# Two-layer convolution and bidirectional state-space mixer block with MLP

A Trainium2 kernel in Tile, and a series of changes to it. Each change is traced through the code, then its result is given.

The kernel runs two layers over 256 context and 512 latent tokens; each layer has a mixer (gated depthwise convolution plus a bidirectional chunked scan), an output projection and a squared-ReLU MLP. Operands are split into a float32r part and a remainder, and TensorE multiplies them in the three passes of `PASSES` into PSUM tiles. The PSUM pools psA (4 slots), psB (3) and psM (1) fill the eight banks. The start block builds the first projections in `head` chunk by chunk, with TensorE's order fixed by `tc.manual_schedule`. Afterwards convolution taps wait in `bg` and scan steps in `side`, and `tick()` emits some of both between projections. Semaphores and slot waits are derived from which instruction touches which tile.

## The inputs

The reference program's inputs, by name, type and shape:

~~~text
x: float32 [1, 512, 1024]
c: float32 [1, 1024]
ctx: float32 [1, 256, 1024]
c_ctx: float32 [1024]
w_mod: float32 [2, 1024, 6144]
b_mod: float32 [2, 6144]
w_in: float32 [2, 1024, 4112]
conv_w: float32 [2, 31, 512]
conv_b: float32 [2, 512]
conv_ln_g: float32 [2, 512]
conv_ln_b: float32 [2, 512]
ssm_conv_w: float32 [2, 5, 2048]
ssm_conv_b: float32 [2, 2048]
dt_bias: float32 [2, 2, 16]
a_log: float32 [2, 2, 16]
d_skip: float32 [2, 2, 16]
ssm_norm_w: float32 [2, 1024]
w_out: float32 [2, 1536, 1024]
ln1_g: float32 [2, 1024]
ln1_b: float32 [2, 1024]
w1: float32 [2, 1024, 4096]
w2: float32 [2, 4096, 1024]
ln2_g: float32 [2, 1024]
ln2_b: float32 [2, 1024]
~~~

## The kernel

This version passes the check below. Parts that the changes do not touch are left out, as marked.

~~~python
from collections import deque
import concourse.bass as bass
import concourse.tile as tile
from concourse import mybir
from concourse._compat import with_exitstack
F32 = mybir.dt.float32
F32R = mybir.dt.float32r
I32 = mybir.dt.int32
AF = mybir.ActivationFunctionType
ALU = mybir.AluOpType
PSUM = bass.MemoryType.PSUM
DRAM = bass.MemoryType.DRAM
DM = 1024
NL = 512
NCX = 256
GRID = 64
KCONV = 31
ALPHA = 4.0 ** 0.25
EPS = 1e-5
DEPTH = 2
CW, CLG, CLB, SW, SB, CB, NW, L1G, L1B, L2G, L2B = 0, 124, 128, 132, 212, 228, 232, 240, 248, 256, 264
MB = 272
NPV = 288
HALVED = 228
GZB, XBB, YB, EB, TB, FXB, FBB, XDB, B0B, RAWB = 4, 6, 4, 3, 2, 2, 3, 2, 2, 2
BGR = 4
SQV = (1, 2, 3)
TAILV = 1
BGP = 100
GSUB = 1
DSUB = "SS"
ZLATE = (0, 1, 2, 3)
CNS = ('aa', 'aa')
CNFRONT = 0
CNP = 100
FOLD = 1
FILLO = 0
FILLM = 4
SIDE = 5
FILL = (2, 4)
LOOK = (2, 2)
GO = 3
GC = 2
BGF = (0, 0)
FSPL = (0, 0, 512, 1024)
FSTEP = 512
FORD = 1
FG = 0
SWB = 3
DTK = (5, 7)
UAT = 2
PAT = 8
SPR = 100
H0F = 1
MLAG = (0, 3)
MPRI = 0
LRES = 5
RB = 5
LATE = (0, 0, 0, 0, 0)
RGATE = 9
RBEG = 6
XSIL = ((), ())
ZSIL = ((), ())
XPO = ()
WPRI = -100
CRP = 100
OPAIRS = ((4, 6, 0, 2, 8, 10), (4, 6, 8, 0, 2, 10))
SEQF = ["s0d0", "s1d1", "o0s2", "o1d2", "r0s3", "s4d3", "t0o2d4", "o3d5", "r1o4", "o5t1", "r2", "t2"]
SEQL = ["s0", "s1d2", "s2", "s3d3", "s4", "o2d4", "o3d5", "r1o4", "o5t1", "r2", "t2"]
@with_exitstack
def block(ctx, tc, a):
    nc = tc.nc
    V, S, G, T, Q = nc.vector, nc.scalar, nc.gpsimd, nc.tensor, nc.sync
    MUL, ADD, SUB = ALU.mult, ALU.add, ALU.subtract
    const = ctx.enter_context(tc.tile_pool(name="const", bufs=1))
    small = ctx.enter_context(tc.tile_pool(name="small", bufs=2))
    rawp = ctx.enter_context(tc.tile_pool(name="rawp", bufs=RAWB))
    splp = ctx.enter_context(tc.tile_pool(name="splp", bufs=3))
    hp = ctx.enter_context(tc.tile_pool(name="hp", bufs=1))
    cap = ctx.enter_context(tc.tile_pool(name="cap", bufs=1))
    dr = ctx.enter_context(tc.tile_pool(name="dr", bufs=1, space=DRAM))
    psA = ctx.enter_context(tc.tile_pool(name="psA", bufs=4, space=PSUM))
    psB = ctx.enter_context(tc.tile_pool(name="psB", bufs=3, space=PSUM))
    psM = ctx.enter_context(tc.tile_pool(name="psM", bufs=1, space=PSUM))
    def pa():
        return psA.tile([128, 512], F32, tag="A", name="pa")
    CNB = [{"a": pa, "b": lambda: pb(), "m": lambda: psM.tile([128, 512], F32, tag="M", name="pc")}[x] for x in "".join(CNS)]
    def pb():
        return psB.tile([128, 512], F32, tag="B", name="pb")
    cst = const.tile([128, 656], F32, name="cst")
    ident, triU, triL, ones, mean_m = (cst[:, i * 128:(i + 1) * 128] for i in range(5))
    sel = cst[:, 640:656]
    pv = const.tile([128, DEPTH, NPV], F32, name="pv")
    pr = const.tile([128, DEPTH, 3, 32], F32, name="pr")
    cst2 = const.tile([128, 8, 32], F32, name="cst2")
    modT = const.tile([128, DEPTH, 3, 2, 16], F32, name="modT")
    dsum = const.tile([128, DEPTH, 16], F32, name="dsum")
    wdt = const.tile([128, DEPTH, 8, 32], F32, name="wdt")
    nhalf = const.tile([128, 8], F32, name="nhalf")
    G.memset(nhalf, -0.5)
    cc = const.tile([128, 8, 2], F32, name="cc")
    Q.dma_start(cc, a["cc"])
    cth = const.tile([128, 8, 2], F32, name="cth")
# ... lines 104 to 107 left out
    def parameters():
        Q.dma_start(cst[:, 0:640], a["consts"][:, 0:640])
        Q.dma_start(pr, a["pr"][None].to_broadcast([128, DEPTH, 3, 32]))
        V.tensor_scalar(pv[:, :, 0:HALVED], pv[:, :, 0:HALVED], 0.5, None, op0=MUL)
        S.activation(pr[:, :, 1, :], pr[:, :, 1, :], AF.Exp)
        V.tensor_scalar(pr[:, :, 1, :], pr[:, :, 1, :], -1.0, None, op0=MUL)
        V.tensor_tensor(dsum, pr[:, :, 2, 0:16], pr[:, :, 2, 16:32], op=ADD)
    grow = dr.tile([DEPTH, 2, 2, DM], F32, name="grow")
    mod_ps = {}
    def mod_load(l, part, kt):
        c0 = part * 2048
        raw = splp.tile([128, 2048], F32, tag="spl", name="mraw")
        Q.dma_start(raw, a["w_mod"][l, kt * 128:(kt + 1) * 128, c0:c0 + 2048])
        return raw
    def mod_step(l, part, kt, raw=None):
# ... lines 123 to 125 left out
        if kt == 0:
            mod_ps[l, part] = psM.tile([128, 512], F32, tag="M", name="pm")
# ... lines 128 to 133 left out
        ms = small.tile([128, 512], F32, tag="misc", name="ms")
        bias = small.tile([128, 512], F32, tag="misc", name="bias")
# ... lines 136 to 154 left out
    clock = {"t": 0, "bg": BGR, "fill": 1}
    def later(lag, fn, group=None):
        side.append((clock["t"] + lag, fn, group))
    def tick(mod_ok=True):
        clock["t"] += 1
        n = 2 if len(side) > SIDE else 1
        while n and side and side[0][0] <= clock["t"]:
            side.popleft()[1]()
            n -= 1
        if bg:
            p = tc.cur_priority
            tc.cur_priority = p + BGP
            for _ in range(clock["bg"]):
                if bg:
                    bg.popleft()()
            tc.cur_priority = p
        if mod_wait and mod_wait[0][0] <= clock["t"]:
            mod_step(*mod_wait.popleft()[1])
        if mod_ok and fill and clock["t"] % clock["fill"] == 0:
            f = fill.popleft()
            lag = MLAG[state["x"] is not None]
            if lag:
                mod_wait.append((clock["t"] + lag, (*f, ahead(MPRI, mod_load, *f))))
            else:
                mod_step(*f)
    def mod_rest():
        while mod_wait:
            mod_step(*mod_wait.popleft()[1])
        while fill:
            mod_step(*fill.popleft())
    def flush(group=None):
        while bg and group is None:
            bg.popleft()()
        while side and (group is None or any(x[2] == group for x in side)):
            side.popleft()[1]()
    def modvec(l, which, r, lng, lnb):
        sh = modT[:, l, 0, r, 0:8] if which == 0 else modT[:, l, 1, r, 8:16]
        sc = modT[:, l, 0, r, 8:16] if which == 0 else modT[:, l, 2, r, 0:8]
        A = small.tile([128, 8], F32, tag="mvA", name="mvA", bufs=4)
        B = small.tile([128, 8], F32, tag="mvB", name="mvB", bufs=4)
# ... lines 195 to 201 left out
        nB = small.tile([128, 8], F32, tag="mvN", name="mvN", bufs=4)
        V.tensor_scalar(nB, B, -1.0, None, op0=MUL)
        return A, B, nB
    def ahead(n, fn, *args):
        p = tc.cur_priority
        tc.cur_priority = p - n
        r = fn(*args)
        tc.cur_priority = p
        return r
# ... lines 211 to 228 left out
    def sub_engine(u, i):
        if u[0] in ("in", "z"):
            return G if i % GSUB == 0 else V
        if u[0] == "out":
            return G if plan.index(u) % GO == 0 and not ostate["late"] else V
        return V
    ostate = {"late": True, "n": 0}
    def emit_unit():
        i = state["next"]
        u = plan[i]
        if u[0] == "out" and state["hid"] is not None and i % 2:
            raw = state["hid"].tile([128, 1024], F32, tag="raw", name="raw", bufs=2)
        else:
            raw = rawp.tile([128, 1024], F32, tag="raw", name="raw")
# ... lines 243 to 250 left out
        if state["x"] is not None and state["n"] % 4 == 0:
            s = state["x"].tile([128, 2, 1024], F32R, tag="splx", name="splx")
        else:
            s = splp.tile([128, 2, 1024], F32R, tag="spl", name="spl")
# ... lines 255 to 258 left out
    def weight(u, look=None):
        if look is None:
            look = LOOK[state["x"] is not None]
        i = state["used"]
        assert plan[i] == u, (plan[i], u)
        while state["next"] < min(len(plan), i + 1 + look):
            ahead(WPRI, emit_unit)
        state["used"] += 1
        return ready.pop(i)
    PASSES = ((0, 0), (0, 1), (1, 0))
    def rsqrt(v, n, tag):
        y = small.tile([128, max(n, 2)], F32, tag=tag + "y", name="rsy")[:, 0:n]
        G.tensor_tensor(y, v, nhalf[:, 0:n], op=ALU.pow)
        return y
    def split_h(Hd, kt, t0, n, src, A, B, tmp, E=V, j=None, nB=None):
        j = kt if j is None else j
        hi = Hd[:, kt, 0, t0:t0 + n]
        S.activation(hi, src, AF.Identity, bias=B[:, j:j + 1], scale=A[:, j:j + 1])
        if nB is None:
            V.tensor_scalar(tmp, src, A[:, j:j + 1], B[:, j:j + 1], op0=MUL, op1=ADD)
            E.tensor_tensor(Hd[:, kt, 1, t0:t0 + n], tmp, hi.bitcast(F32), op=SUB)
        else:
            S.activation(tmp, hi.bitcast(F32), AF.Identity, bias=nB[:, j:j + 1])
            V.scalar_tensor_tensor(Hd[:, kt, 1, t0:t0 + n], src, A[:, j:j + 1], tmp, op0=MUL, op1=SUB)
    def col_matmul(ps, n, w, H):
        for kt in range(8):
            for i, (x, y) in enumerate(PASSES):
                T.matmul(ps[:, :n], lhsT=w[:, x, kt * 128:(kt + 1) * 128], rhs=H[:, kt, y, :],
                         start=(kt == 0 and i == 0), stop=(kt == 7 and i == 2))
    ccat = dr.tile([8, 128, NCX], F32, name="ccat")
    NT = NCX + NL
    NCH = NT // 128
    def dt_products(l, ps, n, H, half=None):
        for i in range(4) if half is None else (2 * half, 2 * half + 1):
            for j in range(4):
                kt = 4 * (i // 2) + j
                T.matmul(ps[32 * j:32 * j + 32, :n], lhsT=wdt[:, l, kt], rhs=H[:, kt, i % 2, :].bitcast(F32),
                         start=(i == 0), stop=(i == 3), tile_position=(0, 32 * j))
    def mixer(l, full, Hc, Hl, m1, m2, head=None):
# ... lines 298 to 302 left out
        catc = cap.tile([128, 4 * NT + 8 * NL], F32, tag="CA", name="cat")
        conf_acc = catc[:, 0:4 * NT].rearrange("p (m t) -> p m t", m=4)
        cat_y = catc[:, 4 * NT:].rearrange("p (k t) -> p k t", k=8)
        def st(nm):
            return small.tile([128, 2, NCH, 16], F32, tag="d_" + nm, name="d_" + nm, bufs=1)
        D = {}
        def dt_unit():
            w = NCH * 16
            dtT = m2.tile([128, NT], F32, tag="t", name="dtT", bufs=TB)
# ... lines 312 to 318 left out
            def heads():
# ... lines 320 to 346 left out
                D.update(dt=dt, qs=qs, dA=u)
            def sums():
                dA = D["dA"]
                cps = pb()
                T.matmul(cps[:, 0:w], lhsT=triU, rhs=dA[:, 0].rearrange("p c h -> p (c h)"), start=True, stop=True)
                T.matmul(cps[:, w:2 * w], lhsT=triL, rhs=dA[:, 1].rearrange("p c h -> p (c h)"), start=True, stop=True)
                for d in range(2):
                    T.matmul(cps[:, (2 + d) * w:(3 + d) * w], lhsT=ones, rhs=dA[:, d].rearrange("p c h -> p (c h)"),
                             start=True, stop=True)
                csv = cps[:, 0:2 * w].rearrange("p (d c h) -> p d c h", d=2, c=NCH)
                tov = cps[:, 2 * w:4 * w].rearrange("p (d c h) -> p d c h", d=2, c=NCH)
# ... lines 358 to 364 left out
                for c in range(NCH):
                    S.activation(cdec[:, 1, (1 if c < 2 else 7) - c], tov[:, 1, c], AF.Exp)
                V.tensor_tensor(dte, dte, D["dt"], op=MUL)
                ecs = st("ecs")
                S.activation(ecs, cs, AF.Exp)
                D.update(cs=cs, dte=dte, cdec=cdec, ecs=ecs)
            def rows():
                scr = dr.tile([2, 16, NT], F32, name=f"cs_{l}")
                for d in range(2):
                    cT = m2.tile([128, NT], F32, tag="t", name="cT", bufs=TB)
                    for c0, c1 in ((0, 3), (3, 6)):
                        tp = pb()
                        for c in range(c0, c1):
                            T.transpose(tp[0:16, (c - c0) * 128:(c - c0 + 1) * 128], D["cs"][:, d, c, :], ident)
                        S.copy(cT[0:16, c0 * 128:c1 * 128], tp[0:16, 0:(c1 - c0) * 128])
                    Q.dma_start(scr[d], cT[0:16, :])
                D["scr"] = scr
            heads()
            sums()
            rows()
            tick()
        R = 12 if full else 8
        vps = []
        for _ in range(2):
            vp = m1.tile([128, R, GRID + KCONV - 1], F32, tag="vp", name="vp", bufs=2)
            G.memset(vp, 0.0)
            vps.append(vp)
        accs = [conf_acc[:, m, n_lo:NT] for m in range(4)]
        def conf(m, done=None):
            done_ = m == 0 and head is not None
            if done_:
                pA = head["A"]
            else:
                wA = weight(("in", l, m))
                pA = []
                for H, t0, n in segs:
                    ps = pa()
                    col_matmul(ps, n, wA, H)
                    pA.append(ps)
                tick()
                wG = weight(("in", l, 4 + m))
            t = m2.tile([128, NT], F32, tag="t", name="t", bufs=TB)
            for q, (H, t0, n) in enumerate(segs):
                if done_:
                    ps = head["G"][q]
                else:
                    ps = pa()
                    col_matmul(ps, n, wG, H)
                S.activation(t[:, t0:t0 + n], ps[:, :n], AF.Tanh, scale=0.5)
            while len(bg) > KCONV:
                bg.popleft()()
            vp = vps[m % 2]
            if full:
                for r in range(4):
                    lo, hi = max(0, 64 * r - 15), min(NCX, 64 * r + 79)
                    V.scalar_tensor_tensor(vp[:, r, 15 + lo - 64 * r:15 + hi - 64 * r], t[:, lo:hi], 1.0,
                                           pA[0][:, lo:hi], op0=ADD, op1=MUL)
            V.scalar_tensor_tensor(vp[:, R - 8:, 15:15 + GRID], t[:, NCX:].rearrange("p (r w) -> p r w", w=GRID), 1.0,
                                   pA[-1].rearrange("p (r w) -> p r w", w=GRID), op0=ADD, op1=MUL)
            cw = pv[:, l, CW + m * KCONV:CW + (m + 1) * KCONV]
            o = accs[m].rearrange("p (r w) -> p r w", w=GRID)
            run = {"o": o}
            def tap(j):
                if j == 0:
                    if not full:
                        pc = psM.tile([128, 512], F32, tag="M", name="pc")
                        run["o"] = pc.rearrange("p (r w) -> p r w", w=GRID)
                    V.tensor_scalar(run["o"], vp[:, :, 0:GRID], cw[:, 0:1], pv[:, l, CB + m:CB + m + 1], op0=MUL,
                                    op1=ADD)
                else:
                    V.scalar_tensor_tensor(o if j == KCONV - 1 else run["o"], vp[:, :, j:j + GRID], cw[:, j:j + 1],
                                           run["o"], op0=MUL, op1=ADD)
            for j in range(KCONV):
                bg.append(lambda j=j: tap(j))
            if done is not None:
                bg.append(done)
            tick()
        def conf_norm():
            X = {}
            spans = ([(0, NCX)] if full else []) + [(NCX, NL)]
            ch = range(c_out, NCH)
            def centre():
                for t0, n in spans:
                    ps = CNB[2 * l]()
                    for m in range(4):
                        T.matmul(ps[:, :n], lhsT=mean_m, rhs=conf_acc[:, m, t0:t0 + n], start=(m == 0), stop=(m == 3))
                    for m in range(4):
                        V.tensor_tensor(conf_acc[:, m, t0:t0 + n], conf_acc[:, m, t0:t0 + n], ps[:, :n], op=SUB)
            def variance():
                pv_ = CNB[2 * l + 1]()
                for m in range(4):
                    sq = m2.tile([128, NT], F32, tag="t", name="sq", bufs=TB)
                    S.activation(sq[:, n_lo:], accs[m], AF.Square)
                    for c in ch:
                        T.matmul(pv_[:, m * 12 + 2 * c:m * 12 + 2 * c + 2], lhsT=sq[:, c * 128:(c + 1) * 128],
                                 rhs=mean_m[:, 0:2], start=True, stop=True)
                var = small.tile([128, NCH], F32, tag="cvar", name="cvar", bufs=1)
                if not full:
                    V.memset(var, 1.0)
                V.tensor_reduce(var[:, c_out:],
                                pv_[:, 0:48].rearrange("p (m c t) -> p c t m", m=4, t=2)[:, c_out:, 0, :],
                                axis=mybir.AxisListType.X, op=ADD)
                V.tensor_scalar(var, var, EPS, None, op0=ADD)
                X["y"] = rsqrt(var, NCH, "cr")
            def apply():
                prs = []
                for t0, n in spans:
                    ps = CNB[2 * l]()
                    for c in range(t0 // 128, (t0 + n) // 128):
                        o = c * 128 - t0
                        T.matmul(ps[:, o:o + 128], lhsT=X["y"][:, c:c + 1].to_broadcast([128, 128]), rhs=ident,
                                 start=True, stop=True)
                    prs.append((ps, t0, n))
                for m in range(4):
                    for ps, t0, n in prs:
# ... lines 480 to 482 left out
                    t = m2.tile([128, NT], F32, tag="t", name="t", bufs=TB)
                    S.activation(t[:, n_lo:], accs[m], AF.Tanh)
                    V.scalar_tensor_tensor(accs[m], t[:, n_lo:], 1.0, accs[m], op0=ADD, op1=MUL)
            q = [(clock["t"], f, None) for f in (centre, variance, apply)]
            if CNFRONT == 2:
                def low(f):
                    p = tc.cur_priority
                    tc.cur_priority = p + CNP
                    f()
                    tc.cur_priority = p
                side.extendleft((clock["t"], lambda f=f: low(f), None) for f in (apply, variance, centre))
            elif CNFRONT == 3:
                bg.extend((centre, variance, apply))
# ... lines 496 to 499 left out
        def xbc_tile(kt, parts, f):
            wt = weight(("in", l, 8 + kt))
            w = pv[:, l, SW + kt * 5:SW + kt * 5 + 5]
            for H, t0, n in parts:
                ps = pa()
                col_matmul(ps, n, wt, H)
                S.activation(f[:, t0:t0 + n], ps[:, :n], AF.Identity, bias=pv[:, l, SB + kt:SB + kt + 1],
                             scale=w[:, 2:3])
# ... lines 508 to 513 left out
            t = m2.tile([128, NT], F32, tag="t", name="tm", bufs=TB)
# ... lines 515 to 517 left out
        def feat(tag, bufs):
            return m2.tile([128, NT], F32, tag=tag, name=tag, bufs=bufs)
        def prep(g, P):
            flush(("x", l, g - 1))
            xs = []
            for i in range(2):
                xs.append(xbc_tile(2 * g + i, both, m1.tile([128, NT], F32, tag="fx", name="fx", bufs=FXB)))
# ... lines 525 to 532 left out
            def xb_tiles(c):
                tp = pb()
                for i, s in enumerate((xs[0], xs[1], P["B"])):
                    T.transpose(tp[:, i * 128:(i + 1) * 128], s[:, c * 128:(c + 1) * 128], ident)
                xb = m2.tile([128, 384], F32, tag="xb", name="xb", bufs=XBB)
                S.copy(xb, tp[:, 0:384])
                P["XB"][c] = xb
# ... lines 540 to 545 left out
        def prep_z(g, P):
            w0 = weight(("z", l, g, 0))
            w1 = weight(("z", l, g, 1))
            for c2 in range(c_out // 2, 3):
# ... lines 550 to 560 left out
                z = m2.tile([128, 512], F32, tag="gz", name="gz", bufs=GZB)
                S.activation(z, ps, AF.Tanh, scale=0.5)
                if g in ZSIL[l]:
                    zc = m2.tile([128, NT], F32, tag="t", name="zc", bufs=TB)
# ... lines 565 to 570 left out
        def put_y(kt, c2, src, w):
            if c2 == 0:
                t = m2.tile([128, NT], F32, tag="t", name="yst", bufs=TB)
                S.activation(t[:, 0:256], src, AF.Copy, scale=w)
                Q.dma_start(ccat[kt], t[:, 0:256])
            else:
                S.activation(cat_y[:, kt, (c2 - 1) * 256:c2 * 256], src, AF.Copy, scale=w)
        def ssd(g, P):
            hs = 4 * g
            E2 = V if g == 3 and TAILV else G
            X = dict(W=[None] * NCH, cbd=[None] * NCH, y=[None] * NCH, ss=[None] * 3)
            def rev(k):
                return (1 if k < 2 else 7) - k
            def states(k):
                if k == 0:
                    X["H"] = m2.tile([128, 5, 512], F32, tag="hst", name="hst", bufs=1)
                Hs = X["H"]
                cf, cb = k, rev(k)
                xd = m2.tile([128, 2, 256], F32, tag="xd", name="xd", bufs=XDB)
# ... lines 590 to 604 left out
            def decay(c):
                B0 = m2.tile([128, 4, 128], F32, tag="b0", name="b0", bufs=B0B)
                E = m2.tile([128, 4, 128], F32, tag="E", name="E", bufs=EB)
# ... lines 608 to 621 left out
                cbd = m2.tile([128, 8], F32, tag="cbd", name="cbd", bufs=4)
# ... lines 623 to 626 left out
                W = E
                X["W"][c], X["cbd"][c] = W, cbd
            def output(c):
                Hs = X["H"]
                x = P["XB"][c][:, 0:256]
                W = X["W"][c]
                pd = pb()
                for h in range(4):
                    T.matmul(pd[:, h * 64:(h + 1) * 64], lhsT=W[:, h], rhs=x[:, h * 64:(h + 1) * 64],
                             start=True, stop=True)
                dirs = [(d, k) for d, k in ((0, c), (1, rev(c))) if k > 0]
                po = pb()
                for d, k in dirs:
                    T.matmul(po[:, d * 256:(d + 1) * 256], lhsT=P["C"][:, c * 128:(c + 1) * 128],
                             rhs=Hs[:, k - 1, d * 256:(d + 1) * 256], start=True, stop=True)
                d0, d1 = dirs[0][0], dirs[-1][0] + 1
                to = m2.tile([128, 2, 256], F32, tag="xd", name="to", bufs=XDB)
# ... lines 644 to 646 left out
                y = m2.tile([128, 256], F32, tag="y", name="y", bufs=YB)
# ... lines 648 to 653 left out
                if c % 2 == 0:
                    X["ss"][c // 2] = m2.tile([128, 2], F32, tag="ssq", name="ssq", bufs=3)
                S.activation(to[:, 0], y, AF.Square, scale=1.0 / 16, accum_out=X["ss"][c // 2][:, c % 2:c % 2 + 1])
                X["y"][c] = y
            def normalise(c2):
                ss = X["ss"][c2]
                G.tensor_scalar(ss, ss, 4 * EPS, None, op0=ADD)
                rs = rsqrt(ss, 2, "yr")
                for cc_ in range(2):
                    y = X["y"][2 * c2 + cc_]
                    S.activation(y, y, AF.Copy, scale=rs[:, cc_:cc_ + 1])
            def store(c2):
                tp = pb()
                for cc_ in range(2):
                    y = X["y"][2 * c2 + cc_]
                    for i in range(2):
                        T.transpose(tp[:, i * 256 + cc_ * 128:i * 256 + (cc_ + 1) * 128], y[:, i * 128:(i + 1) * 128],
                                    ident)
                for i in range(2):
                    put_y(2 * g + i, c2, tp[:, i * 256:(i + 1) * 256], pv[:, l, NW + 2 * g + i:NW + 2 * g + i + 1])
            if full:
                seq = SEQF
            else:
                seq = SEQL
            act = dict(s=states, d=decay, o=output, r=normalise, t=store)
            for p in seq:
                later(0, lambda p=p: [act[p[i]](int(p[i + 1])) for i in range(0, len(p), 2)], ("s", l, g))
        conf(0)
        if full:
            dt_unit()
        for g in range(4):
            if g < 3:
                conf(g + 1, conf_norm if g == 2 else None)
            if g == 0 and not full:
                dt_unit()
            P = dict(XB=[None] * NCH, gz=[None] * 3)
# ... lines 690 to 699 left out
    def mixer_plan(l):
        u = []
        for g in range(4):
            for m in {0: (0, 1), 1: (2,), 2: (3,), 3: ()}[g]:
                u += [("in", l, m), ("in", l, 4 + m)]
            u += [("in", l, 8 + 2 * g), ("in", l, 9 + 2 * g), ("in", l, 16 + g),
                  ("in", l, 20 + g), ("z", l, g, 0), ("z", l, g, 1)]
        return u
    def load_row(op, tag, src):
        t = op.tile([128, DM], F32, tag=tag, name=tag, bufs=1)
        Q.dma_start(t, src.to_broadcast([128, DM]))
        return t
    def new_stats():
        return small.tile([128, 2, 2, 6], F32, tag="bst", name="bst", bufs=3)
    def row_rstd(st, j0=0, n=2):
        mv = small.tile([128, 2, 2], F32, tag="bmv", name="bmv")
        for j in range(n):
            V.bn_aggr(mv[:, j], st[:, j0 + j])
        ve = small.tile([128, 2], F32, tag="bve", name="bve")[:, 0:n]
        V.tensor_scalar(ve, mv[:, 0:n, 1], EPS, None, op0=ADD)
        return mv, rsqrt(ve, n, "ln")
    def row_norm(st, rts):
        mv, y = row_rstd(st)
        nb = small.tile([128, 2], F32, tag="bnb", name="bnb")
        V.scalar_tensor_tensor(nb, mv[:, :, 0], -1.0, y, op0=MUL, op1=MUL)
        for j in range(2):
            S.activation(rts[j], rts[j], AF.Identity, bias=nb[:, j:j + 1], scale=y[:, j:j + 1])
    def to_feature(rts, Hd, t0, AB, group):
        n = 256
        def piece(k2):
            tp = pb()
            for i in range(2):
                kt = 2 * k2 + i
                for j, rt in enumerate(rts):
                    T.transpose(tp[:, i * 256 + j * 128:i * 256 + (j + 1) * 128], rt[:, kt * 128:(kt + 1) * 128], ident)
            for i in range(2):
                tmp = small.tile([128, 512], F32, tag="misc", name="tmp")
                split_h(Hd, 2 * k2 + i, t0, n, tp[:, i * 256:i * 256 + n], AB[0], AB[1], tmp[:, :n],
                        nB=AB[2])
        for k2 in range(4):
            later(0, lambda k2=k2: piece(k2), group)
    def outproj(l, cats, is_ctx, t0, pairs, xsrc, xdst, op, o2, group):
# ... lines 742 to 746 left out
        def split(kt, cl):
            cr = op.tile([128, 2, 512], F32R, tag="cr", name="cr", bufs=2)
# ... lines 749 to 754 left out
            for b0, b1, src in srcs:
                S.copy(cr[:, 0, b0:b1], src)
                ostate["n"] += 1
                (G if not ostate["late"] and ostate["n"] % GC == 0 else V).tensor_tensor(cr[:, 1, b0:b1], src, cr[:, 0, b0:b1].bitcast(F32), op=SUB)
            return cr
        def load_ctx(kp):
            if not is_ctx or kp < 4:
                return None
            cl = op.tile([128, 2, 256], F32, tag="cl", name="cl", bufs=2)
            Q.dma_start(cl, ccat[kp - 4:kp - 2].rearrange("k p t -> p k t"))
            return cl
        def load_res():
            flush(group)
            for j in range(nt):
                rt = o2.tile([128, DM], F32, tag="r", name="r", bufs=RB)
                Q.dma_start(rt, xsrc[j * 128:(j + 1) * 128, :])
                rts.append(rt)
        def matmuls(ps, cr, w, kp, k):
            for j in range(nt):
                for i, (x, y) in enumerate(PASSES):
                    T.matmul(ps[j], lhsT=cr[:, y, j * 128:(j + 1) * 128], rhs=w[:, x, k * 512:(k + 1) * 512],
                             start=(kp == OPAIRS[l][0] and k == 0 and i == 0), stop=(kp == OPAIRS[l][-1] and k == 1 and i == 2))
        def evacuate(ps, hf):
            sl = slice(hf * 512, (hf + 1) * 512)
            for j in range(nt):
                tmp = small.tile([128, 512], F32, tag="misc", name="tmp")
                V.tensor_tensor(tmp, ps[j], pairs[j // 2][0][:, sl], op=MUL)
                V.scalar_tensor_tensor(rts[j][:, sl], rts[j][:, sl], ALPHA, tmp, op0=MUL, op1=ADD)
                V.bn_stats(sts[j // 2][:, j % 2, hf], rts[j][:, sl])
        if nt == 4:
            for hf in range(2):
                ps = [pa() for _ in range(nt)]
                ostate["late"] = bool(LATE[hf])
                for kp in OPAIRS[l]:
# ... lines 789 to 791 left out
                        matmuls(ps, ahead(CRP, split, kp + k, cl), w, kp, k)
                    if kp != OPAIRS[l][-1]:
                        tick()
                if hf == 0:
                    load_res()
                evacuate(ps, hf)
                tick()
        else:
            pss = [[pa() for _ in range(nt)] for _ in range(2)]
            ostate["late"] = bool(LATE[2 if l == 0 else 3 if t0 == 0 else 4])
            for kp in OPAIRS[l]:
# ... lines 803 to 821 left out
    def mlp(l, Hc, Hl, begin, residual, finish, fp):
# ... lines 823 to 825 left out
        acc_ = cap.tile([128, 4 * NT + 8 * NL], F32, tag="CA", name="acc")
        acc = acc_[:, 0:6 * DM].rearrange("p (t c) -> p t c", t=6)
        def act(hd, ps, c0, c1, m_):
            rl = fp.tile([128, 768], F32, tag="rl", name="rl", bufs=2)
            for p, a0, a1 in ps:
                S.activation(rl[:, a0 - c0:a1 - c0], p, AF.Relu)
            m = c1 - c0
            S.activation(hd[:, 0, c0:c1], rl[:, :m], AF.Square)
            (V if m_ in SQV else G).tensor_tensor(rl[:, :m], rl[:, :m], rl[:, :m], op=MUL)
            V.tensor_tensor(hd[:, 1, c0:c1], rl[:, :m], hd[:, 0, c0:c1].bitcast(F32), op=SUB)
        def new_hid():
            return fp.tile([128, 2, 768], F32R, tag="hid", name="hid", bufs=4)
        def cols(ps, w, H, t0, t1):
            for kt in range(8):
                for i, (x, y) in enumerate(PASSES):
                    T.matmul(ps, lhsT=w[:, x, kt * 128:(kt + 1) * 128], rhs=H[:, kt, y, t0:t1],
                             start=(kt == 0 and i == 0), stop=(kt == 7 and i == 2))
        def second(hid, ws, t):
            ps = pa()
            for k in range(4):
                for i, (x, y) in enumerate(PASSES):
                    T.matmul(ps, lhsT=hid[k][:, y, t * 128:(t + 1) * 128],
                             rhs=ws[k // 2][:, x, (k % 2) * 512:(k % 2 + 1) * 512],
                             start=(k == 0 and i == 0), stop=(k == 3 and i == 2))
            return ps
        for ch in range(8):
# ... lines 852 to 877 left out
            else:
                for m in range(4):
# ... lines 880 to 883 left out
                    if Hc is not None:
                        ps = pa()
                        cols(ps[:, 0:256], w, Hc, 0, 256)
                        parts.append((ps[:, 0:256], 0, 256))
                    ps = pa()
                    cols(ps, w, Hl, 0, 512)
                    parts.append((ps, n0, n))
                    act(hd, parts, 0, n, m)
                    tick()
            if ch < 7:
                for hf in range(2):
                    ws = [weight(("w2", l, ch, hf, i)) for i in range(2)]
                    sl = slice(hf * 512, (hf + 1) * 512)
                    for t in range(ntok):
                        ps = second(hid, ws, t)
                        if ch == 0:
                            S.copy(acc[:, t, sl], ps)
                        else:
                            V.tensor_tensor(acc[:, t, sl], acc[:, t, sl], ps, op=ADD)
                        if ch == 6:
                            residual(t, acc[:, t, sl], sl)
                        tick()
            else:
                ws = [weight(("w2", l, ch, hf, i), 3 - 2 * hf - i) for hf in range(2) for i in range(2)]
                for p in range(ntok // 2) if Hc is None else (1, 2, 0):
                    ts = (2 * p, 2 * p + 1)
                    for t, hf in ([(t, hf) for t in ts for hf in range(2)] if Hc is None and FORD else
                                  [(t, hf) for hf in range(2) for t in ts]):
                        ps = second(hid, ws[2 * hf:2 * hf + 2], t)
                        finish(t, acc[:, t, :], ps, hf, slice(hf * 512, (hf + 1) * 512))
                        tick()
    for l in range(DEPTH):
        last = l == DEPTH - 1
        plan += mixer_plan(l)
        if not last:
            plan += [("out", l, hf, k) for hf in range(2) for k in OPAIRS[l]]
        for _ in range(2 if last else 1):
            plan += [("out", l, hf, k) for k in OPAIRS[l] for hf in range(2)]
        for ch in range(8):
            plan += [("w1", l, ch * 4 + m) for m in range(4)]
            plan += [("w2", l, ch, hf, i) for hf in range(2) for i in range(2)]
    xT = cap.tile([128, 4 * NT + 8 * NL], F32, tag="CA", name="xT")[:, 0:8 * NT].rearrange("p (k t) -> p k t", k=8)
    Hc = hp.tile([128, 8, 2, NCX], F32R, tag="Hc", name="Hc")
    Hl = hp.tile([128, 8, 2, NL], F32R, tag="Hl", name="Hl")
    spans0 = ((Hc, 0, NCX, 1), (Hl, NCX, NL, 0))
    head = dict(dt=[pb(), pb()], A=[pa(), pa()], G=[pa(), pa()])
    with tc.manual_schedule(engines={nc.tensor.engine}), tc.tile_pool(name="start", bufs=1) as sp:
        chunk = {}
        def chunk_load(kt):
            raw = sp.tile([128, 8, 2, 128], F32, tag="w", name="w0", bufs=SWB)
            Q.dma_start(raw, a["w_m0"][kt].rearrange("p (k h c) -> p k h c", k=8, h=2))
            Q.dma_start(xT[:, kt, :], a["xT"][128 * kt:128 * (kt + 1), :])
            chunk[kt] = raw
        def chunk_products(kt):
            ps = psM.tile([128, 512], F32, tag="M", name="pm")
            for i in range(2):
                for j in range(4):
                    T.matmul(ps[32 * j:32 * j + 32, 0:256], lhsT=cst2[:, 2 * j + i, :],
                             rhs=chunk[kt][:, 2 * j + i].rearrange("p h c -> p (h c)"),
                             start=(i == 0), stop=(i == 1), tile_position=(0, 32 * j))
            ms = sp.tile([128, 256], F32, tag="ms", name="ms", bufs=2)
            S.copy(ms, ps[:, 0:256])
            chunk[kt] = ps, ms
        def chunk_split(kt):
            ps, ms = chunk.pop(kt)
            for h in range(2):
                T.matmul(ps[:, 256 + 2 * h:258 + 2 * h], lhsT=ms[:, h * 128:(h + 1) * 128], rhs=sel[:, 0:2],
                         start=True, stop=True)
            AB = sp.tile([128, 2, 2], F32, tag="AB", name="AB", bufs=2)
            V.tensor_scalar(AB[:, 0], ps[:, 256:258], pv[:, 0, MB + kt:MB + kt + 1], None, op0=ADD)
            V.tensor_scalar(AB[:, 1], ps[:, 258:260], pv[:, 0, MB + 8 + kt:MB + 9 + kt], 1.0, op0=ADD, op1=ADD)
            for Hd, t0, n, r in spans0:
                tmp = sp.tile([128, 512], F32, tag="tmp", name="tmp", bufs=2)
                split_h(Hd, kt, 0, n, xT[:, kt, t0:t0 + n], AB[:, 1], AB[:, 0], tmp[:, :n],
                        G if kt in XPO and r == 0 else V, j=r)
        def head_products(kt, key):
            w = wA if key == "A" else wG
            for q, (H, t0, n, _) in enumerate(spans0):
                for i, (x, y) in enumerate(PASSES):
                    T.matmul(head[key][q][:, :n], lhsT=w[:, x, kt * 128:(kt + 1) * 128], rhs=H[:, kt, y, :],
                             start=(kt == 0 and i == 0), stop=(kt == 7 and i == 2))
        chunk_load(0)
        Q.dma_start(cst[:, 640:656], a["consts"][:, 640:656])
        Q.dma_start(pv, a["pv"].rearrange("l p n -> p l n"))
        wdraw = small.tile([128, DEPTH, 128], F32, tag="misc", name="wdraw")
# ... lines 969 to 972 left out
        for kt in range(1, SWB):
# ... lines 974 to 976 left out
            chunk_load(kt)
        wA = weight(plan[0], 0)
        wG = weight(plan[1], 0)
        for kt in range(2):
            chunk_products(kt)
            chunk_split(kt)
        for kt in range(8):
# ... lines 984 to 987 left out
            elif kt + SWB == 8:
                emit_unit()
            if kt == 0 and H0F:
                head_products(kt, "A")
            if kt < 6:
                ahead(SPR, chunk_products, kt + 2)
            if kt > 0 or not H0F:
                head_products(kt, "A")
            if kt < 6:
                ahead(SPR, chunk_split, kt + 2)
            head_products(kt, "G")
            if kt in DTK:
                for q, (H, t0, n, _) in enumerate(spans0):
                    dt_products(0, head["dt"][q], n, H, DTK.index(kt) if len(DTK) == 2 else None)
    xcur = a["xin"]
    for l in range(DEPTH):
        last = l == DEPTH - 1
        with tc.tile_pool(name=f"m2_{l}", bufs=1, reuse_waits="tile") as m2:
            with tc.tile_pool(name=f"m1_{l}", bufs=1, side="right", reuse_waits="tile") as m1:
                flush()
                if l == 0:
                    fill.extend((0, p_, kt) for p_ in (1, 2) for kt in range(8))
                    clock["fill"] = FILL[0]
                cats = mixer(l, not last, Hc, Hl, m1, m2, head if l == 0 else None)
                mod_rest()
            op = tc.alloc_tile_pool(name=f"o_{l}", bufs=1, side="right", reuse_waits="tile")
            x1 = dr.tile([NT, DM], F32, name=f"x1_{l}")
            ABl = modvec(l, 1, 0, pv[:, l, L1G:L1G + 8], pv[:, l, L1B:L1B + 8])
            if not last:
                ABc = modvec(l, 1, 1, pv[:, l, L1G:L1G + 8], pv[:, l, L1B:L1B + 8])
            flush()
        with tc.tile_pool(name=f"x_{l}", bufs=1, reuse_waits="tile") as sx, \
                tc.tile_pool(name=f"o2_{l}", bufs=1, reuse_waits="tile") as o2:
            state["x"] = sx
            state["hid"] = op
            if not last:
                fill.extend((1, p_, kt) for p_ in range(3) for kt in range(8))
                clock["fill"] = FILLO or 10 ** 6
            grl = load_row(o2, "gr2", grow[l, 0, 0:1])
            nHl = hp.tile([128, 8, 2, NL], F32R, tag="Hl", name="Hl")
            if not last:
                grc = load_row(o2, "gr", grow[l, 0, 1:2])
                nHc = hp.tile([128, 8, 2, NCX], F32R, tag="Hc", name="Hc")
                outproj(l, cats, True, 0, [(grc, nHc, 0, ABc), (grl, nHl, 0, ABl)], xcur[0:512], x1[0:512],
                        op, o2, "h")
                Hc = nHc
# ... lines 1034 to 1036 left out
            Hl = nHl
            clock["fill"] = FILLM
            late = {}
            def rows2():
                if late:
                    return
                late["lg1"] = load_row(o2, "lg", a["lnr"][l, 0:1])
                late["lb1"] = load_row(o2, "lb", a["lnr"][l, 1:2])
                late["l"] = load_row(o2, "gr2", grow[l, 1, 0:1])
                state["gate"] = late["l"]
                if not last:
                    late["c"] = load_row(o2, "gr", grow[l, 1, 1:2])
                    late["AB"] = [modvec(l + 1, 0, r, pv[:, l, L2G:L2G + 8], pv[:, l, L2B:L2B + 8]) for r in (1, 0)]
            x2 = None if last else dr.tile([NT, DM], F32, name="x2")
# ... lines 1051 to 1053 left out
            def where(t):
                rows2()
                if last:
                    return late["l"], NCX + t * 128
                return late["c" if t < 2 else "l"], t * 128
            def residual(t, ac, sl):
                mod_rest()
                grw_, src = where(t)
                xt = o2.tile([128, DM], F32, tag="r", name="xt", bufs=RB)
# ... lines 1063 to 1070 left out
            def finish(t, ac, ps, hf, sl):
                p = t // 2
                tmp = ps
                if not (last and FOLD):
                    tmp = small.tile([128, 512], F32, tag="misc", name="tmp")
# ... lines 1076 to 1082 left out
                if last:
# ... lines 1084 to 1093 left out
                    nb = small.tile([128, 2], F32, tag="bnb", name="bnb")[:, 0:1]
# ... lines 1095 to 1105 left out
                if p == 0:
                    nH["c"] = hp.tile([128, 8, 2, NCX], F32R, tag="Hc", name="Hc")
                elif "l" not in nH:
                    nH["l"] = hp.tile([128, 8, 2, NL], F32R, tag="Hl", name="Hl")
                for j in range(2):
                    rt = o2.tile([128, DM], F32, tag="r", name="xn", bufs=RB)
# ... lines 1112 to 1117 left out
            fp = tc.alloc_tile_pool(name=f"f_{l}", bufs=1, side="right", reuse_waits="tile")
# ... lines 1119 to 1124 left out
_ORDER = ["consts", "pv", "pr", "cc", "xT", "xin", "w_m0", "w_mod", "b_mod", "w_col", "w_z", "w_dt", "w_out", "w1c", "w2", "lnr"]
def layout(i):
# ... lines 1127 to 1129 left out
    L = w_in.shape[0]
    def cols(w, n):
        k = w.shape[1] // 128
        m = w.shape[2] // n
        return np.ascontiguousarray(
            w.reshape(L, k, 128, m, n).transpose(0, 3, 2, 1, 4)).reshape(L, m, 128, k * n)
# ... lines 1136 to 1138 left out
    d["consts"] = np.concatenate(
        [np.eye(128, dtype=f32), np.triu(one), np.tril(one), one, np.full((128, 128), 1.0 / 512, f32),
         np.tile(np.eye(16, dtype=f32), (8, 1))], axis=1)
    def feat(v):
        return v.reshape(L, -1, 128).transpose(0, 2, 1)
# ... lines 1144 to 1166 left out
def build(arrays):
    import concourse.bacc as bacc
    nc = bacc.Bacc("TRN2", target_bir_lowering=False, num_devices=1)
    a = {k: nc.dram_tensor(k, v.shape, mybir.dt.from_np(v.dtype), kind="ExternalInput").ap() for k, v in arrays.items()}
    a["out"] = nc.dram_tensor("out", (NL, DM), F32, kind="ExternalOutput").ap()
    with tile.TileContext(nc) as tc:
        block(tc, a)
    return nc
def kernel(**inputs):
    from concourse.bass_utils import run_bass_kernel_spmd
    arrays = layout(inputs)
    nc = build(arrays)
    r = run_bass_kernel_spmd(nc, [arrays], core_ids=[0])
    return r.results[0]["out"].reshape(1, NL, DM)
~~~

## The check

Each version is built for the chip and then run in the instruction-level simulator with its race detector on. The run must end, and the outputs must be finite and agree with the reference within bounds. A version can fail by a data race (a PSUM bank conflict among them), a semaphore race, a deadlock, NaN or inf, wrong values, a read of memory that it has not written, or a refusal by the build. The simulator fills memory that was never written with NaN and refuses most reads of bytes that still belong to an earlier tile. Tile gives a tile its slot at its first write; tiles of one tag take their slots in the order in which the code first writes them, while other ready work may be reordered; a deadlock over slots is found when the kernel is built.

## Change 1, to the kernel above

~~~diff
--- before.py
+++ after.py
@@ -79,9 +79,10 @@
     hp = ctx.enter_context(tc.tile_pool(name="hp", bufs=1))
     cap = ctx.enter_context(tc.tile_pool(name="cap", bufs=1))
     dr = ctx.enter_context(tc.tile_pool(name="dr", bufs=1, space=DRAM))
-    psA = ctx.enter_context(tc.tile_pool(name="psA", bufs=4, space=PSUM))
-    psB = ctx.enter_context(tc.tile_pool(name="psB", bufs=3, space=PSUM))
+    psA = ctx.enter_context(tc.tile_pool(name="psA", bufs=3, space=PSUM))
+    psB = ctx.enter_context(tc.tile_pool(name="psB", bufs=2, space=PSUM))
     psM = ctx.enter_context(tc.tile_pool(name="psM", bufs=1, space=PSUM))
+    psC = ctx.enter_context(tc.tile_pool(name="psC", bufs=1, space=PSUM))
     def pa():
         return psA.tile([128, 512], F32, tag="A", name="pa")
     CNB = [{"a": pa, "b": lambda: pb(), "m": lambda: psM.tile([128, 512], F32, tag="M", name="pc")}[x] for x in "".join(CNS)]
~~~

The change cuts psA from four buffers to three and psB from three to two, and opens a one-buffer PSUM pool, psC, from which no printed line takes a tile. Two things are to be checked: whether the pa() tiles that head, and later outproj, hold at once all get slots in psA, and whether head["dt"] and output's pd and po fit psB's two slots.

`head = dict(dt=[pb(), pb()], A=[pa(), pa()], G=[pa(), pa()])` draws four psA tiles. At kt = 0 `head_products(kt, "A")` first writes both A tiles, then `head_products(kt, "G")` first writes G[0] and G[1]. Every sum takes products until `stop=(kt == 7 and i == 2)` and is read after that, in conf(0). A[0], A[1] and G[0] fill the three slots, so G[1] waits. `tc.manual_schedule(engines={nc.tensor.engine})` keeps TensorE in written order, so the kt = 1 to 7 products of the three holders stand behind G[1]'s first matmul. That matmul waits for a slot, the slot for those products, and they for that matmul.

In psB, head["dt"] draws two tiles and output draws pd and po: two tiles against two slots for each pair. A second fault lies in outproj, where `ps = [pa() for _ in range(nt)]` keeps four sums open at nt == 4. Those sums depend on the start block's results, so the circle in head is met first.

Verdict: it deadlocks.

Result: the version deadlocked.

~~~text
DeadlockException: Deadlock detected!
Tile pa_113 (needed by I-228, InstMatmult from kernel.py::964) is waiting for a slot of tag 'A' of pool 'psA' (bufs=3); all of that tag's slots are held by pa_110, pa_111, pa_112.
Tile w0_309 (needed by I-310, InstDMACopy from kernel.py::935) is waiting for a slot of tag 'w' of pool 'start' (bufs=3); all of that tag's slots are held by w0_192, w0_231, w0_270.
Tile mraw_595 (needed by I-596, InstDMACopy from kernel.py::121) is waiting for a slot of tag 'spl' of pool 'splp' (bufs=3); all of that tag's slots are held by spl_133, spl_138, spl_395.
Tile raw_666 (needed by I-667, InstDMACopy from kernel.py::247) is waiting for a slot of tag 'raw' (without tag= or offset=, a tile's tag is its name) of pool 'rawp' (bufs=2); all of that tag's slots are held by raw_602, raw_607.
[cut]
~~~

## Change 2, to the kernel above

~~~diff
--- before.py
+++ after.py
@@ -452,17 +452,22 @@
                         V.tensor_tensor(conf_acc[:, m, t0:t0 + n], conf_acc[:, m, t0:t0 + n], ps[:, :n], op=SUB)
             def variance():
                 pv_ = CNB[2 * l + 1]()
+                sums = []
                 for m in range(4):
                     sq = m2.tile([128, NT], F32, tag="t", name="sq", bufs=TB)
                     S.activation(sq[:, n_lo:], accs[m], AF.Square)
-                    for c in ch:
-                        T.matmul(pv_[:, m * 12 + 2 * c:m * 12 + 2 * c + 2], lhsT=sq[:, c * 128:(c + 1) * 128],
-                                 rhs=mean_m[:, 0:2], start=True, stop=True)
+                    if m % 2:
+                        V.tensor_tensor(sq[:, n_lo:], sq[:, n_lo:], sums[-1][:, n_lo:], op=ADD)
+                    sums.append(sq)
+                    if m % 2:
+                        for c in ch:
+                            T.matmul(pv_[:, (m // 2) * 12 + 2 * c:(m // 2) * 12 + 2 * c + 2],
+                                     lhsT=sq[:, c * 128:(c + 1) * 128], rhs=mean_m[:, 0:2], start=True, stop=True)
                 var = small.tile([128, NCH], F32, tag="cvar", name="cvar", bufs=1)
                 if not full:
                     V.memset(var, 1.0)
                 V.tensor_reduce(var[:, c_out:],
-                                pv_[:, 0:48].rearrange("p (m c t) -> p c t m", m=4, t=2)[:, c_out:, 0, :],
+                                pv_[:, 0:24].rearrange("p (m c t) -> p c t m", m=2, t=2)[:, c_out:, 0, :],
                                 axis=mybir.AxisListType.X, op=ADD)
                 V.tensor_scalar(var, var, EPS, None, op0=ADD)
                 X["y"] = rsqrt(var, NCH, "cr")
~~~

The change makes variance add the squares of each pair of channel tiles on the vector engine before the mean_m matmuls, so pv_ receives two groups of columns instead of four. Two things are to be checked: whether each sq that sums[-1] names still holds its slot among the TB buffers when it is added, and whether tensor_reduce's view of pv_ covers exactly the columns written.

Inside variance the sq tiles are consecutive first writes of tag "t", which has TB = 2 slots. At m = 0 sq is squared and appended. At m = 1 the second sq takes the other slot, and `sums[-1]` names the first, because `sums.append(sq)` follows the add. That add is the first tile's last reader, and the matmuls of the same iteration are the second's. The m = 2 tile waits for the add and the m = 3 tile for those matmuls; neither needs a later tile. So two tiles are live against two slots, and both adds read a held tile.

With NCH = 6, the matmuls write columns 12·(m // 2) + 2c and the next, for c in `ch = range(c_out, NCH)`. The view of `pv_[:, 0:24]` with m=2, t=2 reads column 12m + 2c from c_out on: the first column of each pair written. Every matmul has start=True; the Trainium skill, "PSUM — Partial Sum Buffer", states that this clears written bits and not data, so earlier columns survive. Both orders of addition give the same mean up to rounding.

Verdict: it passes the check.

Result: the version passed the check.

## Change 3, to the kernel above

~~~diff
--- before.py
+++ after.py
@@ -79,14 +79,21 @@
     hp = ctx.enter_context(tc.tile_pool(name="hp", bufs=1))
     cap = ctx.enter_context(tc.tile_pool(name="cap", bufs=1))
     dr = ctx.enter_context(tc.tile_pool(name="dr", bufs=1, space=DRAM))
-    psA = ctx.enter_context(tc.tile_pool(name="psA", bufs=4, space=PSUM))
-    psB = ctx.enter_context(tc.tile_pool(name="psB", bufs=3, space=PSUM))
+    psA = ctx.enter_context(tc.tile_pool(name="psA", bufs=3, space=PSUM))
+    psB = ctx.enter_context(tc.tile_pool(name="psB", bufs=2, space=PSUM))
     psM = ctx.enter_context(tc.tile_pool(name="psM", bufs=1, space=PSUM))
+    bank = {"C": tc.alloc_tile_pool(name="psC", bufs=1, space=PSUM), "a": 0, "b": 0}
+    def banks():
+        bank.pop("C").release()
+        bank["A"] = ctx.enter_context(tc.tile_pool(name="psA2", bufs=1, space=PSUM))
+        bank["B"] = ctx.enter_context(tc.tile_pool(name="psB2", bufs=1, space=PSUM))
     def pa():
-        return psA.tile([128, 512], F32, tag="A", name="pa")
+        bank["a"] += 1
+        return (bank["A"] if "A" in bank and bank["a"] % 4 == 0 else psA).tile([128, 512], F32, tag="A", name="pa")
     CNB = [{"a": pa, "b": lambda: pb(), "m": lambda: psM.tile([128, 512], F32, tag="M", name="pc")}[x] for x in "".join(CNS)]
     def pb():
-        return psB.tile([128, 512], F32, tag="B", name="pb")
+        bank["b"] += 1
+        return (bank["B"] if "B" in bank and bank["b"] % 3 == 0 else psB).tile([128, 512], F32, tag="B", name="pb")
     cst = const.tile([128, 656], F32, name="cst")
     ident, triU, triL, ones, mean_m = (cst[:, i * 128:(i + 1) * 128] for i in range(5))
     sel = cst[:, 640:656]
@@ -396,19 +403,18 @@
                 pA = head["A"]
             else:
                 wA = weight(("in", l, m))
-                pA = []
+                pA, pG = [], []
                 for H, t0, n in segs:
                     ps = pa()
-                    col_matmul(ps, n, wA, H)
-                    pA.append(ps)
+                    pA.append(ps[:, 0:n])
+                    pG.append(ps[:, 512 - n:512] if n < 512 else pa())
+                    col_matmul(pA[-1], n, wA, H)
                 tick()
                 wG = weight(("in", l, 4 + m))
             t = m2.tile([128, NT], F32, tag="t", name="t", bufs=TB)
             for q, (H, t0, n) in enumerate(segs):
-                if done_:
-                    ps = head["G"][q]
-                else:
-                    ps = pa()
+                ps = head["G"][q] if done_ else pG[q]
+                if not done_:
                     col_matmul(ps, n, wG, H)
                 S.activation(t[:, t0:t0 + n], ps[:, :n], AF.Tanh, scale=0.5)
             while len(bg) > KCONV:
@@ -426,9 +432,9 @@
             run = {"o": o}
             def tap(j):
                 if j == 0:
-                    if not full:
-                        pc = psM.tile([128, 512], F32, tag="M", name="pc")
-                        run["o"] = pc.rearrange("p (r w) -> p r w", w=GRID)
+                    pc = bank["C"].tile([128, 1024], F32, tag="C", name="pc") if full else psM.tile(
+                        [128, 512], F32, tag="M", name="pc")
+                    run["o"] = pc[:, 0:GRID * R].rearrange("p (r w) -> p r w", w=GRID)
                     V.tensor_scalar(run["o"], vp[:, :, 0:GRID], cw[:, 0:1], pv[:, l, CB + m:CB + m + 1], op0=MUL,
                                     op1=ADD)
                 else:
@@ -1009,6 +1015,8 @@
                     fill.extend((0, p_, kt) for p_ in (1, 2) for kt in range(8))
                     clock["fill"] = FILL[0]
                 cats = mixer(l, not last, Hc, Hl, m1, m2, head if l == 0 else None)
+                if l == 0:
+                    banks()
                 mod_rest()
             op = tc.alloc_tile_pool(name=f"o_{l}", bufs=1, side="right", reuse_waits="tile")
             x1 = dr.tile([NT, DM], F32, name=f"x1_{l}")
~~~

The change keeps layer 0's convolution sums in a temporary pool psC, which banks() later exchanges for psA2 and psB2, and lets conf's context A and G products share one PSUM tile. Two things are to be checked: whether the four pa() tiles of head get slots while psA has three, and whether every tap that uses bank["C"] has been emitted before banks() releases it.

`pa()` turns to `bank["A"]` only when `"A" in bank`, and that key is set in banks(), called after `cats = mixer(` in layer 0. head is built before the layer loop, so its four pa() calls all draw on psA with bufs=3. At kt = 0 `head_products(kt, "A")` first writes A[0] and A[1], and `head_products(kt, "G")` then writes G[0]: three slots taken. G[1]'s first matmul waits. The three holders still lack their products for kt = 1 to 7 and are read only afterwards, in conf(0). `tc.manual_schedule(engines={nc.tensor.engine})` keeps TensorE in written order, so those products stand behind the waiting matmul. The matmul needs a slot, the slot needs the products, and the products need the matmul.

For the taps, conf drains bg to at most KCONV = 31 entries before queueing its own 31, and tick() pops up to 4 more per call. The first tap(0) to use `bank["C"]` belongs to conf(0), which reads head's finished sums. The handover in banks() comes later still, so neither psC nor psA2 can open the circle.

Verdict: it deadlocks.

Result: the version deadlocked.

~~~text
DeadlockException: Deadlock detected!
Tile pa_113 (needed by I-228, InstMatmult from kernel.py::969) is waiting for a slot of tag 'A' of pool 'psA' (bufs=3); all of that tag's slots are held by pa_110, pa_111, pa_112.
Tile w0_309 (needed by I-310, InstDMACopy from kernel.py::940) is waiting for a slot of tag 'w' of pool 'start' (bufs=3); all of that tag's slots are held by w0_192, w0_231, w0_270.
Tile mraw_596 (needed by I-597, InstDMACopy from kernel.py::127) is waiting for a slot of tag 'spl' of pool 'splp' (bufs=3); all of that tag's slots are held by spl_133, spl_138, spl_395.
Tile raw_668 (needed by I-669, InstDMACopy from kernel.py::253) is waiting for a slot of tag 'raw' (without tag= or offset=, a tile's tag is its name) of pool 'rawp' (bufs=2); all of that tag's slots are held by raw_603, raw_608.
[cut]
~~~

## Change 4, on top of change 2

This one passes the check and is taken as given; later changes start from it.

~~~diff
--- before.py
+++ after.py
@@ -34,7 +34,7 @@
 CNFRONT = 0
 CNP = 100
 FOLD = 1
-FILLO = 0
+FILLO = 1
 FILLM = 4
 SIDE = 5
 FILL = (2, 4)
@@ -79,14 +79,21 @@
     hp = ctx.enter_context(tc.tile_pool(name="hp", bufs=1))
     cap = ctx.enter_context(tc.tile_pool(name="cap", bufs=1))
     dr = ctx.enter_context(tc.tile_pool(name="dr", bufs=1, space=DRAM))
-    psA = ctx.enter_context(tc.tile_pool(name="psA", bufs=4, space=PSUM))
-    psB = ctx.enter_context(tc.tile_pool(name="psB", bufs=3, space=PSUM))
+    psA = ctx.enter_context(tc.tile_pool(name="psA", bufs=3, space=PSUM))
+    psB = ctx.enter_context(tc.tile_pool(name="psB", bufs=2, space=PSUM))
     psM = ctx.enter_context(tc.tile_pool(name="psM", bufs=1, space=PSUM))
+    bank = {"C": tc.alloc_tile_pool(name="psC", bufs=1, space=PSUM), "a": 0, "b": 0}
+    def banks():
+        bank.pop("C").release()
+        bank["A"] = ctx.enter_context(tc.tile_pool(name="psA2", bufs=1, space=PSUM))
+        bank["B"] = ctx.enter_context(tc.tile_pool(name="psB2", bufs=1, space=PSUM))
     def pa():
-        return psA.tile([128, 512], F32, tag="A", name="pa")
+        bank["a"] += 1
+        return (bank["A"] if "A" in bank and bank["a"] % 4 == 0 else psA).tile([128, 512], F32, tag="A", name="pa")
     CNB = [{"a": pa, "b": lambda: pb(), "m": lambda: psM.tile([128, 512], F32, tag="M", name="pc")}[x] for x in "".join(CNS)]
     def pb():
-        return psB.tile([128, 512], F32, tag="B", name="pb")
+        bank["b"] += 1
+        return (bank["B"] if "B" in bank and bank["b"] % 3 == 0 else psB).tile([128, 512], F32, tag="B", name="pb")
     cst = const.tile([128, 656], F32, name="cst")
     ident, triU, triL, ones, mean_m = (cst[:, i * 128:(i + 1) * 128] for i in range(5))
     sel = cst[:, 640:656]
@@ -426,9 +433,9 @@
             run = {"o": o}
             def tap(j):
                 if j == 0:
-                    if not full:
-                        pc = psM.tile([128, 512], F32, tag="M", name="pc")
-                        run["o"] = pc.rearrange("p (r w) -> p r w", w=GRID)
+                    pc = bank["C"].tile([128, 1024], F32, tag="C", name="pc") if full else psM.tile(
+                        [128, 512], F32, tag="M", name="pc")
+                    run["o"] = pc[:, 0:GRID * R].rearrange("p (r w) -> p r w", w=GRID)
                     V.tensor_scalar(run["o"], vp[:, :, 0:GRID], cw[:, 0:1], pv[:, l, CB + m:CB + m + 1], op0=MUL,
                                     op1=ADD)
                 else:
@@ -682,7 +689,8 @@
                 seq = SEQL
             act = dict(s=states, d=decay, o=output, r=normalise, t=store)
             for p in seq:
-                later(0, lambda p=p: [act[p[i]](int(p[i + 1])) for i in range(0, len(p), 2)], ("s", l, g))
+                later(0, lambda p=p: [act[p[i]](int(p[i + 1])) for i in range(0, len(p), 2)],
+                      None if p in ("r2", "t2") else ("s", l, g))
         conf(0)
         if full:
             dt_unit()
@@ -797,6 +805,7 @@
                         matmuls(ps, ahead(CRP, split, kp + k, cl), w, kp, k)
                     if kp != OPAIRS[l][-1]:
                         tick()
+                clock["fill"] = 10 ** 6
                 if hf == 0:
                     load_res()
                 evacuate(ps, hf)
@@ -931,7 +940,8 @@
     Hc = hp.tile([128, 8, 2, NCX], F32R, tag="Hc", name="Hc")
     Hl = hp.tile([128, 8, 2, NL], F32R, tag="Hl", name="Hl")
     spans0 = ((Hc, 0, NCX, 1), (Hl, NCX, NL, 0))
-    head = dict(dt=[pb(), pb()], A=[pa(), pa()], G=[pa(), pa()])
+    hg = bank["C"].tile([128, 1024], F32, tag="C", name="pc")
+    head = dict(dt=[pb(), pb()], A=[pa(), pa()], G=[hg[:, 0:512], hg[:, 512:1024]])
     with tc.manual_schedule(engines={nc.tensor.engine}), tc.tile_pool(name="start", bufs=1) as sp:
         chunk = {}
         def chunk_load(kt):
@@ -1014,6 +1024,8 @@
                     fill.extend((0, p_, kt) for p_ in (1, 2) for kt in range(8))
                     clock["fill"] = FILL[0]
                 cats = mixer(l, not last, Hc, Hl, m1, m2, head if l == 0 else None)
+                if l == 0:
+                    banks()
                 mod_rest()
             op = tc.alloc_tile_pool(name=f"o_{l}", bufs=1, side="right", reuse_waits="tile")
             x1 = dr.tile([NT, DM], F32, name=f"x1_{l}")
~~~

## Change 5, on top of change 4

~~~diff
--- before.py
+++ after.py
@@ -403,19 +403,18 @@
                 pA = head["A"]
             else:
                 wA = weight(("in", l, m))
-                pA = []
+                pA, pG = [], []
                 for H, t0, n in segs:
                     ps = pa()
-                    col_matmul(ps, n, wA, H)
-                    pA.append(ps)
+                    pA.append(ps[:, 0:n])
+                    pG.append(ps[:, 512 - n:512] if n < 512 else pa())
+                    col_matmul(pA[-1], n, wA, H)
                 tick()
                 wG = weight(("in", l, 4 + m))
             t = m2.tile([128, NT], F32, tag="t", name="t", bufs=TB)
             for q, (H, t0, n) in enumerate(segs):
-                if done_:
-                    ps = head["G"][q]
-                else:
-                    ps = pa()
+                ps = head["G"][q] if done_ else pG[q]
+                if not done_:
                     col_matmul(ps, n, wG, H)
                 S.activation(t[:, t0:t0 + n], ps[:, :n], AF.Tanh, scale=0.5)
             while len(bg) > KCONV:
~~~

The change places conf's 256-column A and G products in the two halves of one pa() tile, and calls pa() for the 512-column G before tick(). Two things are to be checked: whether the finished A sum in ps stays intact when G's first matmul starts in the same bank, and whether the early pG tile can still get its slot after the work that tick() emits.

For the 256-column segment, A is `ps[:, 0:n]` and G is `ps[:, 512 - n:512]` of one bank. A's col_matmul issues 8 × 3 = 24 matmuls; G's `col_matmul(ps, n, wG, H)` is written after tick(), and these matmuls into one bank of one tile keep that order in TensorE's queue. The Trainium skill, "PSUM — Partial Sum Buffer", states that a starting matmul clears the bank's written bits and leaves the data. A gets no further matmul, so its sum stays. `pA[0][:, lo:hi]` reads it within columns 0 to 255.

For 512 columns, pa() is called before tick(), but the slot is given at the first write, in G's col_matmul after tick(). Scan steps such as output and store draw pb() there. conf_norm, whose steps draw pa() through CNB, is appended to bg behind conf(3)'s taps, after that call's middle tick(). So conf in layer 0 needs three psA tiles: the shared one, A and G of the latents. Three slots hold them, and their readers need no fourth.

Verdict: it passes the check.

Result: the version passed the check.
